# A change to a kernel

A Trainium2 kernel in Tile. Each change is traced through the code before it is run; then its result is given, and at the end why.

## The inputs

From the reference program:

~~~python
D_MODEL = 2048
BATCH = 1
SEQ = 512
DEPTH = 2
D_MIX = D_MODEL
HEAD_DIM = 128
N_HEADS_A = 8
N_HEADS_B = 8
D_A = N_HEADS_A * HEAD_DIM
D_B = N_HEADS_B * HEAD_DIM
IDX_HEADS = 16
IDX_DIM = 64
TOPK_MAX = 256
Q_BLOCK = 128
RET_CHUNK = 128
N_BUCKETS = 32
MAX_EXACT = 16
MAX_DISTANCE = 128
ROPE_BASE = 10000.0
EPS = 1e-6
IN_SIZES = (D_A, HEAD_DIM, HEAD_DIM, D_A, IDX_HEADS * IDX_DIM, IDX_DIM, IDX_HEADS, D_B, D_B, D_B, D_B)
N_IN = 2 * D_A + 2 * HEAD_DIM + IDX_HEADS * IDX_DIM + IDX_DIM + IDX_HEADS + 4 * D_B
kernel_name = "hymba_dsa_retnet_hybrid"
_drawn_inputs = setup_inputs
def setup_inputs(seed: int = 0) -> dict:
    key = jax.random.key(seed)
    ks = jax.random.split(key, 12)
    f32 = jnp.float32
    x = jax.random.normal(ks[0], (BATCH, SEQ, D_MODEL), f32)
    c = jax.random.normal(ks[1], (BATCH, D_MODEL), f32)
    positions = jnp.broadcast_to(jnp.arange(SEQ, dtype=jnp.int32)[None, :], (BATCH, SEQ))
    rel_bias = 0.5 * jax.random.normal(ks[2], (N_BUCKETS, N_HEADS_A), f32)
    norm_gain = 1.0 + 0.05 * jax.random.normal(ks[3], (DEPTH, D_MODEL), f32)
    w_mod = 0.5 * D_MODEL ** -0.5 * jax.random.normal(ks[4], (DEPTH, D_MODEL, 3 * D_MODEL), f32)
    b_mod = 0.02 * jax.random.normal(ks[5], (DEPTH, 3 * D_MODEL), f32)
    w_in = D_MODEL ** -0.5 * jax.random.normal(ks[6], (DEPTH, D_MODEL, N_IN), f32)
    q_norm_gain = 1.0 + 0.05 * jax.random.normal(ks[7], (DEPTH, HEAD_DIM), f32)
    k_norm_gain = 1.0 + 0.05 * jax.random.normal(ks[8], (DEPTH, HEAD_DIM), f32)
    ret_norm_gain = 1.0 + 0.05 * jax.random.normal(ks[9], (DEPTH, D_B), f32)
    w_out = D_MIX ** -0.5 * jax.random.normal(ks[10], (DEPTH, D_MIX, D_MODEL), f32)
    return {"x": x, "c": c, "positions": positions, "rel_bias": rel_bias,
            "norm_gain": norm_gain, "w_mod": w_mod, "b_mod": b_mod, "w_in": w_in,
            "q_norm_gain": q_norm_gain, "k_norm_gain": k_norm_gain,
            "ret_norm_gain": ret_norm_gain, "w_out": w_out}
def setup_inputs(seed=0):
    import zlib
    import numpy as np
    out = dict(_drawn_inputs(seed))
    spreads = {}
    factors = {'rel_bias': 3.762,
     'norm_gain': 2.748,
     'b_mod': 2.718,
     'q_norm_gain': 8.0,
     'k_norm_gain': 8.0,
     'ret_norm_gain': 5.435}
    for name, (base, spread) in spreads.items():
        noise = np.random.default_rng([zlib.crc32(name.encode()), seed]).standard_normal(out[name].shape)
        drawn = base * np.exp(spread * noise) if base else spread * noise
        out[name] = __import__('jax').numpy.asarray(drawn.astype(out[name].dtype))
    for name, factor in factors.items():
        out[name] = (out[name] * factor).astype(out[name].dtype)
    return out
~~~

## The kernel

This version passes the check below. Parts that the changes do not touch are left out, as marked.

~~~python
import math
from collections import deque
from contextlib import ExitStack
import numpy as np
import concourse.bass as bass
import concourse.tile as tile
from concourse import mybir
from concourse._compat import with_exitstack
F32 = mybir.dt.float32
F32R = mybir.dt.float32r
BF = mybir.dt.bfloat16
I32 = mybir.dt.int32
AF = mybir.ActivationFunctionType
OP = mybir.AluOpType
PSUM = bass.MemoryType.PSUM
DRAM = bass.MemoryType.DRAM
AX = mybir.AxisListType
P = 128
T = 512
NB = T // P
D = 2048
KT = D // P
# ... lines 23 to 26 left out
QA, KA, VA, GA, QI, KI, WI, QB, KB, VB, GB = (
    0, 1024, 1152, 1280, 2304, 3328, 3392, 3408, 4432, 5456, 6480)
EPS = 1e-6
NEG = -1e30
REPL = -3e38
TOPK = 128
TI = T - TOPK
GBUFS = 28
QC = 256
W12, W11, W22, S3, S1, S2, S4 = range(7)
SEVEN = [("P1", W11, "B11"), ("P6", S2, "T2"), ("P7", S3, "T3"), ("P5", S1, "T1"),
# ... lines 38 to 44 stand in the diff
        ("E", 0, 2, 6), ("E", 1, 2, 6), ("S", 2), ("E", 2, 2, 8), ("E", 3, 2, 8), ("S", 3),
        ("S", 4), ("E", 6, 4, 12), ("E", 7, 4, 12), ("S", 5), ("E", 4, 3, 12), ("E", 5, 3, 12), ("S", 6), ("S", 7)]
NE = 8
EARLY = [max(it[3] for it in PLAN if it[0] == "E" and it[1] == i) for i in range(NE)]
FREE = (2, 3, 4)
RMOD = 4.0
RBIAS, KBIAS = 6.0, 3
REST = [(0, 2, k) for k in range(16)] + [(1, q, k) for k in range(16) for q in (0, 1)] + [(1, 2, k) for k in range(16)]
# ... lines 53 to 58 left out
def shape_constants():
# ... lines 60 to 67 left out
    for k in range(1, 16):
        thr.append(float(math.ceil(16.0 * 2.0 ** (3.0 * k / 16.0) - 1e-9)))
# ... lines 70 to 80 left out
def laid_out(host):
    cst, dec = shape_constants()
    prm = np.zeros((P, C_ALL - C_END), np.float32)
    def put(c0, rows):
        prm[:, c0 - C_END:c0 - C_END + rows.shape[0]] = rows.T
# ... lines 86 to 95 left out
    seq = [(0, q, k) for k in range(KT) for q in (0, 1)] + REST
    mod = np.stack([host["w_mod"][l][:, q * D + P * k:q * D + P * (k + 1)].T for l, q, k in seq])
    return {"xt": np.ascontiguousarray(host["x"].reshape(T, D).T), "positions": host["positions"].reshape(T),
            "wmod": mod, "w_in": host["w_in"], "w_out": host["w_out"],
            "const": np.concatenate([cst, prm], axis=1), "decay": dec}
class Group:
    def __init__(self, W, cols, kper, kind, nt, act, evac, pool="pj", pre=None, post=None, name="", kr=(0, KT), t0=0):
        self.W, self.cols, self.kper, self.kind, self.nt = W, cols, kper, kind, nt
        self.act, self.evac, self.pool, self.pre, self.post, self.name = act, evac, pool, pre, post, name
        self.N = sum(w for _, w in cols)
        self.k0, self.k1 = kr
        self.t0 = t0
        self.nch = (self.k1 - self.k0) // kper
        self.ps = None
        self.by_ch = {}
@with_exitstack
def hybrid_trunk(ctx, tc, xt, positions, wmod, w_in, w_out, cst_d, dec_d, out):
    nc = tc.nc
    arena = ctx.enter_context(tc.tile_pool(name="arena", bufs=1))
    ring = ctx.enter_context(tc.tile_pool(name="ring", bufs=3))
    gen = ctx.enter_context(tc.tile_pool(name="gen", bufs=GBUFS))
    small = ctx.enter_context(tc.tile_pool(name="small", bufs=1))
    psum = ctx.enter_context(tc.tile_pool(name="psum", bufs=4, space=PSUM))
    dram = ctx.enter_context(tc.tile_pool(name="dram", bufs=1, space=DRAM))
# ... lines 120 to 122 left out
    stt = nc.vector.scalar_tensor_tensor
    tt = nc.vector.tensor_tensor
    ts = nc.vector.tensor_scalar
    dma = nc.sync.dma_start
    adma = nc.scalar.dma_start
    def G(name, dt=F32):
        return gen.tile([P, T], dt, name=name, tag="g")
    def gen_mw(name, dt=F32):
        return gen.tile([P, D], dt, name=name, tag="mw", bufs=MWBUFS)
    def MW():
# ... lines 133 to 138 stand in the diff
        return small.tile([P, n], dt, name=name, tag=tag or name, bufs=bufs)
    def f(a):
        return a.bitcast(F32)
    def transposed(o, i, idn):
        nc.tensor.transpose(o, i, idn)
    cst = sm("cst", C_ALL)
    posi = gen.tile([P, T], I32, name="posi", tag="g")
    dma(cst[:, :C_CAUS], cst_d[:, :C_CAUS])
# ... lines 147 to 150 left out
    eps = sm("eps", 1)
    nc.vector.memset(eps, EPS)
    onesr = sm("onesr", P, dt=F32R)
    zero = sm("zero", P)
    nc.vector.memset(zero, 0.0)
    xs_d = [xt.rearrange("(k p) t -> k p t", p=P), dram.tile([KT, P, T], F32, name="xs1")]
    bias_d = dram.tile([NB, P, HA, T], F32, name="bias_d")
    cs = sm("cs", KT)
    cb = sm("cb", D)
    gqk = [sm(f"gqk{l}", 1) for l in range(DEPTH)]
# ... lines 161 to 164 left out
    MD = [sm(f"md{l}", 3 * KT) for l in range(DEPTH)]
    MB = [sm(f"mb{l}", 3 * KT) for l in range(DEPTH)]
    for l in range(DEPTH):
        b = MB[l][:, :2 * KT].rearrange("p (k a) -> p a k", a=2)
        nc.vector.tensor_copy(b[:, 0], bm(l, 0, KT))
        stt(b[:, 1], bm(l, KT, KT), 1.0, ng(l, 0, KT), op0=OP.add, op1=OP.mult)
        nc.vector.tensor_copy(MB[l][:, 2 * KT:], bm(l, 2 * KT, KT))
    def mod_col(l, q, k):
        n = 2 * k + q if q < 2 else 2 * KT + k
        return MD[l][:, n:n + 1]
    tasks = deque()
    flags = set()
    def spawn(g):
        tasks.append(g)
    def fill(budget):
        spent = 0.0
        for g in list(tasks):
            if spent >= budget:
                break
            while True:
                r = next(g, None)
# ... lines 186 to 191 left out
                    break
    def need(flag):
        n = 0
        while flag not in flags:
            n += 1
            assert n < 10000 and tasks, flag
            fill(1e9)
        if n:
# ... lines 200 to 206 stand in the diff
        row = 2 * ch * P * D + col
        for o, at, gap in ((0, QC, P * D - QC), (2 * QC, 0, P * D + QC)):
# ... lines 209 to 244 stand in the diff
        t = G("wf") if i in FREE else ring.tile([P, 1024], F32, name="wf", tag="wf")
        if g.kind == "7":
            seven_load(t, g, ch)
            wf[i] = t
            return
        v = t[:, :g.kper * g.N].rearrange("p (k n) -> p k n", n=g.N)
        o = 0
        for c0, w in g.cols:
            src = g.W[(g.k0 + ch * g.kper) * P:(g.k0 + (ch + 1) * g.kper) * P, c0:c0 + w]
            dma(v[:, :, o:o + w], src.rearrange("(k p) n -> p k n", p=P))
            o += w
        wf[i] = t
    def split_hi(i):
        g, ch = stream[i]
# ... lines 259 to 263 left out
        act(h[:, :n], wf[i][:, :n], AF.Copy)
        whl[i] = h
    def split_lo(i):
        g, ch = stream[i]
# ... lines 268 to 271 left out
        lo = G("wl", F32R) if i in FREE else ring.tile([P, 1024], F32R, name="wl", tag="wl")
        tt(lo[:, :n], wf.pop(i)[:, :n], f(whl[i][:, :n]), op=OP.subtract)
        whl[i] = (whl[i], lo)
    def ahead(nd, ns, nh=0):
        while st["dma"] < min(nd, len(stream)):
            load_chunk(st["dma"])
            st["dma"] += 1
        while st["hi"] < min(max(ns, nh), len(stream)):
            split_hi(st["hi"])
            st["hi"] += 1
            if st["split"] < ns:
                split_lo(st["split"])
                st["split"] += 1
        while st["split"] < min(ns, len(stream)):
            split_lo(st["split"])
            st["split"] += 1
    def step(budget=3.0, modn=2):
        i = st["i"]
        st["i"] += 1
        g, ch = stream[i]
        first, last = ch == 0, ch == g.nch - 1
        ahead(i + 5, i + 3)
        if g.pre:
            g.pre(ch)
        st["mod"] += modn
        if whl:
# ... lines 298 to 304 stand in the diff
        if g.post:
            g.post(ch)
        if last:
            fill(budget)
            if DEBUG:
                print(i, g.name, [t.__name__ for t in tasks])
    def chunk_mm(i, only=None, late=None):
        g, ch = stream[i]
        if g.ps is None:
            g.ps = [psum.tile([P, T], F32, name=f"pj{n}", tag=g.pool) for n in range(g.nt)]
        end = only is None or only == g.kper - 1
        last = end and ch == g.nch - 1
        wh, wl = whl.pop(i) if end else whl[i]
        for n in range(g.nt):
            for kk in range(g.kper) if only is None else (only,):
                k = g.k0 + ch * g.kper + kk
                ah, al = g.act(k)
                s0, s1 = k == g.k0, k == g.k1 - 1
                if g.kind == "t":
                    o = kk * g.N + n * P
                    q, ah, al = g.ps[n][:, :T - g.t0], ah[:, g.t0:], al[:, g.t0:]
                    mm(q, wh[:, o:o + P], ah, start=s0, stop=False)
                    mm(q, wh[:, o:o + P], al, start=False, stop=False)
                    mm(q, wl[:, o:o + P], ah, start=False, stop=s1)
                else:
                    q = g.ps[n][:, :g.N]
                    o = kk * g.N
                    mm(q, ah[:, n * P:(n + 1) * P], wh[:, o:o + g.N], start=s0, stop=False)
                    mm(q, ah[:, n * P:(n + 1) * P], wl[:, o:o + g.N], start=False, stop=False)
                    mm(q, al[:, n * P:(n + 1) * P], wh[:, o:o + g.N], start=False, stop=s1)
            if last:
                if late is None:
                    g.evac(n, g.ps[n])
                else:
                    late.append((g.evac, n, g.ps[n]))
        if last:
            g.ps = None
    def mod_add(l, q, k, w, lo=0, hi=D):
        init = mpart["t"] if lo else 0.0
        a = mod_col(l, q, k)
        if hi < D:
            a = mpart["t"] = sm("mp", 1, bufs=4)
        if "gate" in state:
            nc.gpsimd.tensor_copy(a, state["gate"])
        nc.vector.tensor_tensor_reduce(w[:, lo:hi], w[:, lo:hi], cb[:, lo:hi], scale=ng(l, k, 1) if q == 1 else 1.0,
                                       scalar=init, op0=OP.mult, op1=OP.add, accum_out=a)
# ... lines 351 to 353 left out
    steps0 = [(b, lo, lo + D // 2) for b in range(4) for lo in (0, D // 2)] + [(b, 0, D) for b in range(4, 2 * KT)]
    m0 = {"load": 0, "add": 0, "mw": 0}
    m0_tile, m0_last = {}, {}
    def mod0_loads(lim=None):
        while m0["load"] < len(steps0):
            n = m0["load"]
            b, lo, hi = steps0[n]
# ... lines 361 to 363 left out
            if lo == 0:
                keys = [("mw", m0["mw"] % MWBUFS)] + [("HP", j) for j in range(b // 4 + 1, KT // 2)]
                free = [k for k in keys if k not in m0_last or m0_last[k] < done - (b < 2 * KT - 4)]
                if not free:
                    break
                k = min(free, key=lambda k: m0_last.get(k, -1))
# ... lines 370 to 372 left out
                else:
                    m0_tile[b] = arena.tile([P, D], F32, name="mw0", tag=f"HP{k[1]}")
                m0_last[k] = b
            dma(m0_tile[b][:, lo:hi], wmod[b][:, lo:hi])
            m0["load"] += 1
    def mod0_add():
        n = m0["add"]
        mod0_loads(n + 1)
        b, lo, hi = steps0[n]
        mod_add(0, b % 2, b // 2, m0_tile[b], lo, hi)
        end = b % 2 == 1 and hi == D
        if end:
            mod_end(0, b - 1, 2)
        m0["add"] += 1
        mod0_loads()
        return b // 2, end, (hi - lo) / D
# ... lines 389 to 398 stand in the diff
        for j, (l, q, k) in enumerate(REST):
            for lo in (0, D // 2):
                load(j + MWBUFS - 1, lo)
                mod_add(l, q, k, tiles[j], lo, lo + D // 2)
                if lo and k == KT - 1 and q:
                    mod_end(l, *((0, 2 * KT) if q == 1 else (2 * KT, KT)))
# ... lines 405 to 410 stand in the diff
        if k % 2 == 0:
            HP[k // 2] = arena.tile([P, 4 * T], F32R, name=name, tag=f"HP{k // 2}")
        o = 2 * T * (k % 2)
        t = HP[k // 2][:, o:o + 2 * T]
        return t[:, :T], t[:, T:]
    def make_h(l, k, xt, rstd, between=None):
        u = G("u")
        hh, hl = HLT(k, "h")
        for c, r in zip(HALF, rstd) if isinstance(rstd, list) else [(slice(0, T), rstd)]:
            stt(u[:, c], xt[:, c], mod_col(l, 1, k), r, op0=OP.mult, op1=OP.mult)
            act(hh[:, c], u[:, c], AF.Identity, bias=mod_col(l, 0, k))
        if between:
            between()
        for c in HALF if isinstance(rstd, list) else [slice(0, T)]:
            stt(hl[:, c], u[:, c], mod_col(l, 0, k), f(hh[:, c]), op0=OP.add, op1=OP.subtract)
        Hh[k], Hl[k] = hh, hl
    def put_y(k, yt):
        hh, hl = HLT(k, "y")
        act(hh, yt, AF.Copy)
        tt(hl, yt, f(hh), op=OP.subtract)
        Hh[k], Hl[k] = hh, hl
    YT = {}
    def put_seven(p, y0, y1):
        a, b = slice(0, QC), slice(QC, 2 * QC)
        hp = arena.tile([P, 4 * T], F32R, name="y", tag=f"HP{p}")
        t13, t24 = G("t13"), G("t24")
        tt(t13[:, a], y0[:, b], y0[:, a], op=OP.subtract)
        tt(t13[:, b], y0[:, b], y1[:, b], op=OP.add)
        tt(t24[:, a], y1[:, b], t13[:, a], op=OP.add)
        tt(t24[:, b], y1[:, a], t24[:, a], op=OP.subtract)
        split = [("B11", y0[:, a], hp, 0, 4 * QC), ("T1", t13[:, a], hp, QC, 5 * QC), (("B21", "B22"), y1, hp, 2 * QC, 6 * QC)]
        e3 = G("e3", F32R)
        split += [("T3", t13[:, b], e3, 0, QC)]
        names = {}
        def put(keys, src, th, oh, tl, ol):
            n = src.shape[-1]
            hi, lo = th[:, oh:oh + n], tl[:, ol:ol + n]
            act(hi, src, AF.Copy)
            tt(lo, src, f(hi), op=OP.subtract)
            for j, key in enumerate(keys):
                c = slice(j * QC, (j + 1) * QC)
                names[key] = hi[:, c], lo[:, c]
        for key, src, t, oh, ol in split:
# ... lines 454 to 459 stand in the diff
    def add_sq(ssq, xt, k):
        if k == 0:
            act(ssq, xt, AF.Square)
        else:
            q = G("sq")
            act(q, xt, AF.Square)
            tt(ssq, ssq, q, op=OP.add)
    wz = sm("wz", P, dt=BF)
    nc.vector.memset(wz, 0.0)
    def warm(n, on=None):
        if n:
            ps = PX("pw")
            if on is not None:
                mm(ps[:, P:P + 1], ones, on, start=True, stop=True)
            for _ in range(n):
                mm(ps[:, :P], wz, wz, start=True, stop=True)
    HALF = (slice(0, T // 2), slice(T // 2, T))
    def rstd_col(pss, n, then=None, tag="px"):
        r = sm("rcol", NB)
        nc.vector.tensor_reduce(r, pss[:, :n].rearrange("p (k j) -> p j k", j=NB), axis=AX.X, op=OP.add)
        act(r, r, AF.Sqrt, bias=eps, scale=1.0 / D)
# ... lines 481 to 483 left out
        state["prb"] = []
        for c in HALF:
            pb = psum.tile([P, T], F32, name="prb", tag=tag)[:, c]
            for j in range(2):
                n = c.start // P + j
                mm(pb[:, j * P:(j + 1) * P], r[:, n:n + 1].to_broadcast([P, P]), ident, start=True, stop=True)
            state["prb"].append(pb)
    def copy_rstd():
        state["rstd"] = G("rstd")
        for c, pb in zip(HALF, state.pop("prb")):
            act(state["rstd"][:, c], pb, AF.Copy)
    X = {}
    state = {}
    def load_x(k):
        X[k] = A(k, "xT")
        dma(X[k], xs_d[0][k])
# ... lines 500 to 503 left out
    def bcast_c(i):
        ps = PX("pc")
        for j in range(4):
            n = 4 * i + j
            mm(ps[:, j * P:(j + 1) * P], cs[:, n:n + 1].to_broadcast([P, P]), ident, start=True, stop=True)
        return ps
    def make_xr(k):
        if "prb" in state:
            for c, pb in zip(HALF, state["prb"]):
                tt(X[k][:, c], X[k][:, c], pb, op=OP.mult)
        else:
            tt(X[k], X[k], state["rstd"], op=OP.mult)
        return X[k]
    def make_h0(k, xr):
        hv = G("hv") if k < HVA else xr
        hh, hl = HLT(k, "h")
        act(hh, xr, AF.Identity, bias=mod_col(0, 0, k), scale=mod_col(0, 1, k))
        if k < HVA:
            ts(hv, xr, mod_col(0, 1, k), mod_col(0, 0, k), op0=OP.mult, op1=OP.add)
# ... lines 523 to 525 left out
        tt(hl, hv, f(hh), op=OP.subtract)
        Hh[k], Hl[k] = hh, hl
        yield
    def start():
# ... lines 530 to 532 left out
        dma(posi, bass.AP(tensor=positions.tensor, offset=positions.offset, ap=[[0, P], [1, T]]))
# ... lines 534 to 558 left out
        pss = psum.tile([P, T], F32, name="prs", tag="pj")
        ssq, col = G("ssq"), 0
# ... lines 561 to 586 left out
        st.update(have=0, t=RMOD, tb=0.0, done=0)
        hgen, xr = {}, {}
# ... lines 589 to 591 left out
        def mod_step():
            if m0["add"] < len(steps0):
                b, lo, hi = steps0[m0["add"]]
                if b % 2 and hi == D:
                    get_xr(b // 2)
                k, end, size = mod0_add()
            else:
                end, size = False, 1
# ... lines 600 to 611 left out
        late, after = [], None
        for i, only, kend, cost in WORK:
# ... lines 614 to 625 left out
            end = only is None or only == stream[i][0].kper - 1
# ... lines 627 to 661 left out
    def pre_l1(ch):
# ... lines 663 to 680 left out
        g.ps = [psum.tile([P, T], F32, name=f"pj{n}", tag=g.pool) for n in range(g.nt)]
        for hf in range(2):
# ... lines 683 to 702 left out
        ts(n, n, magic, None, op0=OP.subtract)
# ... lines 704 to 720 left out
        tt(r, r, n, op=OP.add)
# ... lines 722 to 735 left out
    def bias_parts():
# ... lines 737 to 744 left out
        parts = []
# ... lines 746 to 768 left out
        ps = PX("pb")
# ... lines 770 to 804 left out
    def layer(l):
        W_in, W_out = w_in[l], w_out[l]
        first = l == 0
        L = {}
        def evac_s(j, ps):
# ... lines 810 to 871 left out
        def idx_task(nt):
# ... lines 873 to 875 left out
            for j in range(1, NB):
# ... lines 877 to 884 left out
                for hd in range(2):
                    r = G("relu")
                    act(r[:, :w], pp[hd][:, :w], AF.Relu)
                    c0 = j * 16 + 2 * nt + hd
# ... lines 889 to 934 left out
        def rot_task(g, got):
            hl = {}
            for n in (0, 2, 1, 3):
# ... lines 938 to 940 left out
                hi = A(2 * n, "rh", F32R)
                lo = A(2 * n + 1, "rl", F32R)
# ... lines 943 to 950 left out
        def ret_task(h, q, k):
# ... lines 952 to 965 left out
            S = {}
# ... lines 967 to 973 left out
            def split(ps, d, width):
                s, sh, sl = G("s"), G("sh", F32R), G("sl", F32R)
# ... lines 976 to 1004 left out
            sq = G("rsq")
# ... lines 1006 to 1023 left out
        Y = {}
# ... lines 1025 to 1039 left out
        def rq_task(g, got):
# ... lines 1041 to 1047 left out
            while ("mask", l) not in flags or "bias" not in flags:
                yield 0.0, False
            for n in range(4):
                h = 4 * g + n
                ps = PX("pqt")
                for j in range(NB):
                    transposed(ps[:, j * P:(j + 1) * P], got[j][:, n * P:(n + 1) * P], ident)
                qh = A(h, "qh", F32R)
                ql = A(4 + n, "ql", F32R) if g == 0 else G("ql", F32R)
                act(qh, ps, AF.Copy)
                tt(ql, ps, f(qh), op=OP.subtract)
# ... lines 1059 to 1063 left out
        def att_task(h, qh, ql):
            bt = {}
            for key, js in (("a", (0, 1)), ("b", (2,)), ("c", (3,))):
                t = G("bias")
                o = 0
                for j in js:
                    w = P * (j + 1)
                    dma(t[:, o:o + w], bias_d[j][:, h, :w])
# ... lines 1072 to 1074 left out
            while h > 0 and ("att1", l, h - 1) not in flags:
                yield 0.0, False
            Lt = {}
            def logits(ps, o, j):
                w = max(P * (j + 1), 256)
                qb = slice(j * P, (j + 1) * P)
# ... lines 1081 to 1084 left out
            def soft(j, ps, o):
# ... lines 1086 to 1088 left out
                mx, su = sm("mx", 1, bufs=6), sm("su", 1, bufs=6)
                tt(v, ps[:, o:o + w], v, op=OP.add)
                nc.vector.tensor_tensor_reduce(v, v, L["mask"][j][:, :w], scale=1.0, scalar=-3e38,
                                               op0=OP.add, op1=OP.max, accum_out=mx)
                ts(mx, mx, -1.0, None, op0=OP.mult)
                act(v, v, AF.Exp, bias=mx, accum_out=su)
                nc.vector.reciprocal(su, su)
                Lt[j] = (v, su)
            ps = PX("plg")
            logits(ps, 0, 0)
            logits(ps, 256, 1)
            ps2 = PX("plg")
            logits(ps2, 0, 2)
            soft(0, ps, 0)
            soft(1, ps, 256)
            soft(2, ps2, 0)
            yield 2.5, False
            ps = PX("plg")
            logits(ps, 0, 3)
            soft(3, ps, 0)
# ... lines 1109 to 1115 stand in the diff
                return
            both = (pairs.pop(h), Lt)
            PT = {}
            for n, parts in enumerate((((0, 0), (0, 1)), ((0, 2), (0, 3)), ((1, 2), (1, 3)), ((2, 2), (2, 3)), ((1, 1), (3, 3)))):
                ps = PX("ptr")
                hi, lo = G("pth", F32R), G("ptl", F32R)
                for m, (kt_, j) in enumerate(parts):
                    PT[kt_, j] = (hi, lo, 2 * P * m)
# ... lines 1124 to 1126 left out
                act(hi, ps, AF.Copy)
                tt(lo, ps, f(hi), op=OP.subtract)
# ... lines 1129 to 1131 left out
            ps = [PX("patt"), PX("patt")]
            for half, j0, n in ((0, 0, 2), (0, 1, 1), (1, 0, 2), (1, 1, 2), (1, 2, 2), (1, 3, 1)):
                hi, lo, o = PT[j0, max(2 * half, j0)]
                vb = slice(j0 * P, (j0 + 1) * P)
                dst = ps[half][:, T - 2 * P * n:]
                i = slice(o, o + 2 * P * n)
                last = j0 == 2 * half + 1
                mm(dst, L["VH"][:, vb], hi[:, i], start=j0 == 0, stop=False)
                mm(dst, L["VH"][:, vb], lo[:, i], start=False, stop=False)
                mm(dst, L["VL"][:, vb], hi[:, i], start=False, stop=last)
            for e in range(2):
                y = A(h - 1 + e, "att")
                for half in range(2):
                    act(y[:, 2 * P * half:2 * P * (half + 1)].rearrange("p (b q) -> p b q", q=P),
                        ps[half].rearrange("p (b e q) -> p e b q", e=2, q=P)[:, e], AF.Copy)
                Y[h - 1 + e] = y
                flags.add(("att", l, h - 1 + e))
            yield 0.0, False
        def evac_g(base):
            def ev(n, ps):
                k = base + n
                need(("att", l, k) if k < 8 else ("ret", l, k - 8))
                s = G("silu")
                act(s, ps, AF.Silu)
                tt(Y[k], Y[k], s, op=OP.mult)
# ... lines 1157 to 1163 stand in the diff
                g.ps = {}
                for n, (prod, _, _) in enumerate(SEVEN):
                    t = psum.tile([P, T], F32, name="p7", tag="px" if n < 4 else "pj")
                    own = g.end and prod == "P3"
                    u = psum.tile([P, T], F32, name="p7", tag="pj") if own else t
                    g.ps[prod] = t, [t[:, :QC], u[:, :QC] if own else t[:, QC:]], own
            chs = range(ch, min(ch + 2, g.nch)) if g.end and ch == g.nch - 2 else range(ch, ch + 1)
            parts = [whl.pop(i + d)[2] for d in range(len(chs))]
            last = chs[-1] == g.nch - 1
            for prod, q, b in SEVEN:
                for m in range(2):
                    _, dst, own = g.ps[prod]
                    c = slice(m * P, (m + 1) * P)
                    for part, k in zip(parts, chs):
                        (wh, wl), (bh, bl) = part(q), YT[k][b]
                        stop = k == g.nch - 1 and (own or m == 1)
# ... lines 1180 to 1184 left out
                if last:
                    if prod in g.fin and not own:
                        for m in range(2):
                            seven_fin(g, prod, m)
                    seven_out(g, prod)
            if last:
                g.ps = None
        res = {}
        def xs_of(d, g, i, t):
            k = 4 * g.idx + 2 * i
# ... lines 1195 to 1203 stand in the diff
                        dma(halves(res[i, t]), xs_of(xs_d[l], g, i, t))
            return pre
        def gated(g, i, v):
            for m in range(2):
                c = slice(m * QC, (m + 1) * QC)
                act(v[:, c], v[:, c], AF.Copy, scale=mod_col(l, 2, 4 * g.idx + 2 * i + m))
        def seven_put(g, i, t, v):
            gated(g, i, v)
            if g.end:
                r = res.pop((i, t))
                tt(v, v, r, op=OP.add)
# ... lines 1215 to 1220 stand in the diff
            tt(r, r, v, op=OP.add)
            g.fin[prod] = i, t, r
        def seven_fin(g, prod, m):
            i, t, r = g.fin[prod]
            c = slice(m * QC, (m + 1) * QC)
# ... lines 1226 to 1231 stand in the diff
                u["1"] = G("u1")
                act(u["1"], ps, AF.Copy)
            elif prod == "P6":
                u["2"] = G("u2")
                tt(u["2"], ps, u["1"], op=OP.add)
                if g.end:
                    seven_base(g, "P2", 0, 0, u.pop("1"))
            elif prod == "P7":
                u["3"] = G("u3")
                tt(u["3"], ps, u["2"], op=OP.add)
            elif prod == "P5":
                tt(u["2"], ps, u["2"], op=OP.add)
                v = G("uc")
                tt(v, ps, u["3"], op=OP.add)
                seven_base(g, "P3", 0, 1, u.pop("2"))
                if g.end:
                    seven_base(g, "P4", 1, 0, u.pop("3"))
                seven_put(g, 1, 1, v)
            elif prod not in g.fin:
# ... lines 1251 to 1259 stand in the diff
            def pre(ch):
                if ch == 0:
                    for n in range(4):
# ... lines 1263 to 1286 stand in the diff
            w = [whl.pop(i + d) for d in range(2)]
            nh = T // 2
            state["prb"] = []
            for hf, c in enumerate(HALF):
# ... lines 1291 to 1297 stand in the diff
                        (ah, al), o = hact(kt), kk % 2 * g.N + n * P
                        mm(ps, wh[:, o:o + P], ah[:, c], start=kk == 0, stop=False)
                        mm(ps, wh[:, o:o + P], al[:, c], start=False, stop=False)
                        mm(ps, wl[:, o:o + P], ah[:, c], start=False, stop=kk == 3)
                    t = X[k]
                    stt(t[:, c], ps, mod_col(l, 2, k), t[:, c], op0=OP.mult, op1=OP.add)
                    v = q[n // 2][:, n % 2 * nh:(n % 2 + 1) * nh]
                    act(v, t[:, c], AF.Square)
                    if n < 2:
# ... lines 1307 to 1320 stand in the diff
                if not hf:
                    make_hh(0, 0)
# ... lines 1323 to 1329 stand in the diff
                t = G("part")[:, :w]
                act(t, ps[:, :w], AF.Copy)
                part[key, n] = t
            return ev
        def joined(keys, evac, w, base=0):
            def ev(n, ps):
                t = G("join")[:, :w]
                tt(t, ps[:, :w], part.pop(keys[n]), op=OP.add)
                evac(base + n, t)
            return ev
        if first:
            def more(key, w):
                def ev(n, ps):
                    t = part[key, n]
# ... lines 1344 to 1346 left out
            for it in PLAN:
                only = None
                if it[0] == "S":
                    if ("S", it[1]) not in made:
                        made["S", it[1]] = len(gs)
                        gs.append((S, it[1]))
                    ids = [made["S", it[1]]]
                    only = it[2] if len(it) > 2 else None
                else:
                    _, i, a, b = it[:4]
                    only = it[4] if len(it) > 4 else None
                    if (i, a, b) not in made:
                        cols = [(QI + 256 * i, 256)] if i < 4 else [(QB + P * (i - 4), P), (KB + P * (i - 4), P)]
                        kper = next(k for k in (4, 3, 2) if (b - a) % k == 0)
                        t0 = TOPK if i < 4 else 0
                        g = Group(W_in, cols, kper, "t", 2, hact, (more if a else keep)(i, T - t0), pool="px", name="B", kr=(a, b), t0=t0)
                        made[i, a, b] = [len(gs) + ch for ch in range(g.nch)]
                        gs += [(g, ch) for ch in range(g.nch)]
                    ids = made[i, a, b]
                for i in ids:
                    g, ch = gs[i]
                    k0 = g.k0 + ch * g.kper
                    n = 1 if only is not None else g.kper
                    WORK.append((i, only, k0 + (g.kper if only is None else only + 1), n * (1.85 if g is S else 1.36)))
            seq = [Group(W_in, [(QI + 512 * i, 512)], 2, "t", 4, hact,
                         joined([(2 * i, 0), (2 * i, 1), (2 * i + 1, 0), (2 * i + 1, 1)], evac_qi(4 * i), TI),
                         name="Q3", kr=(EARLY[2 * i], KT), t0=TOPK) for i in range(2)]
        else:
            seq = [S] + [Group(W_in, [(QI + 512 * g, 512)], 2, "t", 4, hact, evac_qi(4 * g), name="QI", t0=TOPK)
                         for g in range(2)]
        seq += [Group(W_in, [(VB + 512 * g, 512)], 2, "tok", 4, hact, evac_vb(g), name="VB") for g in range(2)]
        for g in range(4):
            cols = [(QB + 256 * g, 256), (KB + 256 * g, 256)]
            if first and 4 + 2 * g < NE:
                keys = [(4 + 2 * g, 0), (5 + 2 * g, 0), (4 + 2 * g, 1), (5 + 2 * g, 1)]
                seq.append(Group(W_in, cols, 2, "t", 4, hact, joined(keys, evac_qk(g), T), name="QK",
                                 kr=(EARLY[4 + 2 * g], KT)))
            else:
                seq.append(Group(W_in, cols, 2, "t", 4, hact, evac_qk(g), name="QK"))
# ... lines 1386 to 1407 stand in the diff
        for g in seq:
            gs += [(g, ch) for ch in range(g.nch)]
        return gs
    n0 = None
    WORK = []
    for l in range(DEPTH):
        gs = layer(l)
        stream.extend(gs)
# ... lines 1416 to 1419 left out
    modgen = mod_rest()
    for i in range(NS, len(stream)):
        step(BUD, MODN[i >= n0].get(stream[i][0].name, 0) if not n0 - MX0 <= i < n0 else 0)
    while tasks:
# ... lines 1424 to 1426 left out
def kernel(**inputs):
# ... lines 1428 to 1431 left out
    for name, a in laid_out({n: np.ascontiguousarray(inputs[n]) for n in _INS}).items():
        arrays[f"in_{name}_dram"] = a
        args.append(nc.dram_tensor(f"in_{name}_dram", a.shape, mybir.dt.from_np(a.dtype),
                                   kind="ExternalInput").ap())
    args.append(nc.dram_tensor("out_0_dram", (D, T), F32, kind="ExternalOutput").ap())
# ... lines 1437 to 1439 left out
    return np.ascontiguousarray(r.results[0]["out_0_dram"].T).reshape(1, T, D)
~~~

## The check

Each version is built for the chip and then run in the instruction-level simulator with its race detector on. The run must end, and the outputs must be finite and agree with the reference within bounds. A version can fail by a data race, a semaphore race, a deadlock, NaN or inf, wrong values, a read of memory that it has not written, or a refusal by the build. The simulator fills memory that was never written with NaN and refuses most reads of bytes that still belong to an earlier tile. Tile gives a tile its slot at its first write; tiles of one tag take their slots in the order in which the code first writes them, while other ready work may be reordered; a deadlock over slots is found when the kernel is built. The race detector takes semaphore waits and drains, with what follows from them, as order. Queue order serves between TensorE's matmuls and transposes, except in the row-tile case below; on another engine it does not order a compute instruction's write after an earlier compute instruction's read, whatever the distance. It also counts as data races, when nothing orders them, two engines on one PSUM bank and 32-partition quadrant, reads included; two matmuls from different row tiles of one tiling mode into one bank and quadrant; and two Pool instructions in which different Q7 cores both read or both write the same 16 partitions, the cores being counted from each operand's start partition. A wait on an engine's compute instruction covers its earlier compute instructions. Most reads of SBUF or PSUM bytes last written under another tensor's name are refused, padding included.

## Change 1, to the kernel above

~~~diff
--- before.py
+++ after.py
@@ -38,7 +38,11 @@
          ("P2", W12, "B21"), ("P4", W22, "T4"), ("P3", S4, "B22")]
 BUD = 4.0
 MWBUFS = 2
-MODN = [{"QA": 0.5, "GA": 1.0, "GB": 1.5, "OUT": 1.65}, {"QK": 0.5, "GA": 1.0}]
+NW = 3
+SWAP = NW % 2
+MODN = [{"QK": 0.4, "QA": 1.5, "GA": 2.0, "GB": 2.625, "OUT": 2.5}, {"QK": 0.5, "GA": 1.0}]
+MODSTOP = 42
+RELOAD = {0: (0, 1, 2), 1: (3, 4, 5), 2: (6, 7), 3: (8, 9), 4: (10, 11)}
 DEBUG = False
 PLAN = [("S", 0, 0), ("E", 0, 0, 2, 0), ("S", 0, 1), ("E", 0, 0, 2, 1), ("E", 1, 0, 2),
         ("E", 2, 0, 2), ("E", 3, 0, 2), ("E", 4, 0, 3), ("E", 5, 0, 3), ("S", 1), ("E", 6, 0, 4), ("E", 7, 0, 4),
@@ -133,6 +137,8 @@
         return gen_mw("mw")
     def PX(name):
         return psum.tile([P, T], F32, name=name, tag="px")
+    def PB(name):
+        return psum.tile([P, T], F32, name=name, tag=("px", "pj")[SWAP])
     def A(i, name, dt=F32):
         return arena.tile([P, T], dt, name=name, tag=f"A{i}")
     def sm(name, n, tag=None, bufs=1, dt=F32):
@@ -200,7 +206,7 @@
             print("drained for", flag, n)
     stream = []
     wf, whl = {}, {}
-    st = {"dma": 0, "hi": 0, "split": 0, "i": 0, "mod": 0.0}
+    st = {"dma": 0, "hi": 0, "split": 0, "i": 0, "mod": 0.0, "modn": 0, "modon": False}
     seven = {}
     def seven_load(t, g, ch):
         w, col = g.W, g.cols[0][0]
@@ -209,36 +215,43 @@
             dma(t[:, o:o + 2 * QC].rearrange("p (b c) -> p b c", c=QC),
                 bass.AP(tensor=w.tensor, offset=w.offset + row + at, ap=[[D, P], [gap, 2], [1, QC]]))
     def seven_hi(i):
-        if "sum" not in seven:
-            seven["sum"] = sm("wsum", D, tag="cb")
-        w, s = wf[i], seven["sum"][:, i % 2 * 1024:(i % 2 + 1) * 1024]
+        w = wf[i]
         h = ring.tile([P, 1024], F32R, name="wh", tag="wh")
         act(h[:, :3 * QC], w[:, QC:], AF.Copy)
-        tt(s[:, :2 * QC].rearrange("p (b c) -> p b c", c=QC), w[:, :QC].unsqueeze(1).to_broadcast([P, 2, QC]),
+        big = stream[i][0].l == 1
+        if big:
+            if "sum" not in seven:
+                seven["sum"] = sm("wsum", D, tag="cb")
+            o = i % 2 * 1024
+            s = [seven["sum"][:, o + n * T:o + (n + 1) * T] for n in range(2)]
+        else:
+            s = [G(f"s{n}") for n in range(2)]
+        tt(s[0].rearrange("p (b c) -> p b c", c=QC), w[:, :QC].unsqueeze(1).to_broadcast([P, 2, QC]),
            w[:, 2 * QC:].rearrange("p (b c) -> p b c", c=QC), op=OP.subtract)
-        tt(s[:, 2 * QC:3 * QC], w[:, 2 * QC:3 * QC], s[:, QC:2 * QC], op=OP.subtract)
-        tt(s[:, 3 * QC:], w[:, QC:2 * QC], s[:, 2 * QC:3 * QC], op=OP.subtract)
+        tt(s[1][:, :QC], w[:, 2 * QC:3 * QC], s[0][:, QC:], op=OP.subtract)
+        tt(s[1][:, QC:], w[:, QC:2 * QC], s[1][:, :QC], op=OP.subtract)
         if i % 3 < 2:
             t = gen_mw("ws", F32R)
-            pieces = [(t[:, :1024], t[:, 1024:], slice(0, 1024))]
+            hl = [(t[:, n * T:(n + 1) * T], t[:, 1024 + n * T:1024 + (n + 1) * T]) for n in range(2)]
         else:
-            pieces = [(G("wsh", F32R), G("wsl", F32R), slice(n * T, (n + 1) * T)) for n in range(2)]
-        for sh, _, c in pieces:
-            act(sh, s[:, c], AF.Copy)
-        whl[i] = h, s, pieces
+            hl = [(G("wsh", F32R), G("wsl", F32R)) for n in range(2)]
+        pieces = [(sh, sl, v) for (sh, sl), v in zip(hl, s)]
+        if big and i % 3 < 2:
+            pieces = [(t[:, :1024], t[:, 1024:], seven["sum"][:, o:o + 1024])]
+        for sh, _, v in pieces:
+            act(sh, v, AF.Copy)
+        whl[i] = h, pieces, hl
     def seven_lo(i):
-        h, s, pieces = whl[i]
+        h, pieces, hl = whl[i]
         lo = ring.tile([P, 1024], F32R, name="wl", tag="wl")
         tt(lo[:, :3 * QC], wf.pop(i)[:, QC:], f(h[:, :3 * QC]), op=OP.subtract)
-        for sh, sl, c in pieces:
-            tt(sl, s[:, c], f(sh), op=OP.subtract)
+        for sh, sl, v in pieces:
+            tt(sl, v, f(sh), op=OP.subtract)
         def part(q):
             if q < 3:
                 return h[:, q * QC:(q + 1) * QC], lo[:, q * QC:(q + 1) * QC]
-            c0 = (q - 3) * QC
-            sh, sl, c = next(p for p in pieces if p[2].start <= c0 < p[2].stop)
-            o = c0 - c.start
-            return sh[:, o:o + QC], sl[:, o:o + QC]
+            o = (q - 3) % 2 * QC
+            return tuple(v[:, o:o + QC] for v in hl[(q - 3) // 2])
         whl[i] = h, lo, part
     def load_chunk(i):
         g, ch = stream[i]
@@ -298,7 +311,11 @@
             state["gate"] = f(whl[max(whl)][1][:, :1])
         while st["mod"] >= 1.0:
             st["mod"] -= 1.0
-            next(modgen, None)
+            if st["modon"] or st["modn"] < 2 * MODSTOP:
+                st["modn"] += 1
+                if DEBUG:
+                    print("mod", st["modn"], i, g.name, ch)
+                next(modgen, None)
         if not last:
             fill(budget)
         g.by_ch.get(ch, chunk_mm)(i)
@@ -389,10 +406,15 @@
     def mod_rest():
         tiles = {}
         def load(j, lo):
-            if j < len(REST):
+            if j < len(REST) and (j < MODSTOP or st["modon"]):
                 if lo == 0:
                     tiles[j] = MW()
                 dma(tiles[j][:, lo:lo + D // 2], wmod[2 * KT + j][:, lo:lo + D // 2])
+        def resume():
+            st["modon"] = True
+            for lo in (0, D // 2):
+                load(MODSTOP, lo)
+        state["resume"] = resume
         for j in range(MWBUFS - 1):
             for lo in (0, D // 2):
                 load(j, lo)
@@ -405,6 +427,9 @@
                 yield
             tiles.pop(j)
     modgen = iter(())
+    def mod_on():
+        state["resume"]()
+        st["mod"] = -MODN[0]["OUT"]
     Hh, Hl = {}, {}
     HP = {}
     def HLT(k, name):
@@ -454,6 +479,26 @@
             put((key,) if isinstance(key, str) else key, src, t, oh, t, ol)
         eh, el = A(2 * p, "eh", F32R), A(2 * p + 1, "el", F32R)
         put(("T2", "T4"), t24, eh, 0, el, 0)
+        YT[p] = names
+    def put_both(p, y0, y1):
+        a, b = slice(0, QC), slice(QC, 2 * QC)
+        t13, t24 = G("t13"), G("t24")
+        tt(t13[:, a], y0[:, b], y0[:, a], op=OP.subtract)
+        tt(t13[:, b], y0[:, b], y1[:, b], op=OP.add)
+        tt(t24[:, a], y1[:, b], t13[:, a], op=OP.add)
+        tt(t24[:, b], y1[:, a], t24[:, a], op=OP.subtract)
+        put_y(2 * p, y0)
+        put_y(2 * p + 1, y1)
+        names = {}
+        for k, keys in ((2 * p, ("B11", "B12")), (2 * p + 1, ("B21", "B22"))):
+            for key, c in zip(keys, (a, b)):
+                names[key] = Hh[k][:, c], Hl[k][:, c]
+        for keys, src, hi, lo in ((("T1", "T3"), t13, G("e1", F32R), G("e3", F32R)),
+                                  (("T2", "T4"), t24, A(2 * p, "eh", F32R), A(2 * p + 1, "el", F32R))):
+            act(hi, src, AF.Copy)
+            tt(lo, src, f(hi), op=OP.subtract)
+            for key, c in zip(keys, (a, b)):
+                names[key] = hi[:, c], lo[:, c]
         YT[p] = names
     def hact(k):
         return Hh[k], Hl[k]
@@ -1109,7 +1154,7 @@
             flags.add(("att1", l, h))
             for j in range(NB):
                 v, su = Lt[j]
-                ts(v, v, su, None, op0=OP.mult)
+                act(v, v, AF.Copy, scale=su)
             yield 2.2, False
             if h % 2 == 0:
                 pairs[h + 1] = Lt
@@ -1157,7 +1202,7 @@
             return ev
         def post_seven(ch):
             for p in (ch - 1,) if 0 < ch < 7 else (6, 7) if ch == 7 else ():
-                put_seven(p, Y.pop(2 * p), Y.pop(2 * p + 1))
+                (put_both if first else put_seven)(p, Y.pop(2 * p), Y.pop(2 * p + 1))
         def seven_chunk(i):
             g, ch = stream[i]
             if g.ps is None:
@@ -1195,9 +1240,30 @@
             return d[k:k + 2, :, t * QC:(t + 1) * QC].rearrange("k p c -> p k c")
         def halves(v):
             return v.rearrange("p (k c) -> p k c", c=QC)
-        outv = out.rearrange("(k p) t -> k p t", p=P)
+        outv = xs_d[1] if first else out.rearrange("(k p) t -> k p t", p=P)
+        sq_todo = deque()
+        def squares():
+            while sq_todo:
+                t, v = sq_todo.popleft()
+                c = HALF[t]
+                if not ss:
+                    ss["t"] = G("ssq")
+                s = ss["t"][:, c]
+                if t not in ss:
+                    ss[t] = True
+                    act(s, v[:, :QC], AF.Square)
+                    parts = (1,)
+                else:
+                    parts = (0, 1)
+                q = G("sq")
+                o = QC * parts[0]
+                act(q[:, o:], v[:, o:], AF.Square)
+                for m in parts:
+                    tt(s, s, q[:, m * QC:(m + 1) * QC], op=OP.add)
         def pre_seven(g):
             def pre(ch):
+                if ch == 2:
+                    squares()
                 if ch == g.nch - 3:
                     for i, t in ((0, 0), (0, 1), (1, 0), (1, 1)) if g.end else ((0, 1),):
                         res[i, t] = G("xr")
@@ -1215,6 +1281,8 @@
             else:
                 nc.gpsimd.dma_start(out=halves(v), in_=xs_of(xs_d[l], g, i, t), accum_op=OP.add)
             (dma if g.end else nc.gpsimd.dma_start)(out=xs_of(outv, g, i, t), in_=halves(v))
+            if first:
+                sq_todo.append((t, v))
         def seven_base(g, prod, i, t, v):
             gated(g, i, v)
             r = res.pop((i, t))
@@ -1226,6 +1294,8 @@
             k = 4 * g.idx + 2 * i + m
             stt(r[:, c], g.ps[prod][1][m], mod_col(l, 2, k), r[:, c], op0=OP.mult, op1=OP.add)
             dma(outv[k][:, t * QC:(t + 1) * QC], r[:, c])
+            if first and m:
+                sq_todo.append((t, r))
         def seven_out(g, prod):
             ps, u = g.ps[prod][0], g.u
             if prod == "P1":
@@ -1251,9 +1321,6 @@
                 i, v = (0, u.pop("1")) if prod == "P2" else (1, u.pop("3"))
                 tt(v, ps, v, op=OP.add)
                 seven_put(g, i, 0, v)
-        def post_last(ch):
-            for k in (2 * ch, 2 * ch + 1) if ch < 6 else (12, 13, 14, 15) if ch == 7 else ():
-                put_y(k, Y.pop(k))
         xr = {}
         ss = {}
         def pre_out(g):
@@ -1263,24 +1330,27 @@
                         t = G("xr")
                         dma(t, xs_d[l][4 * g + n])
                         xr[4 * g + n] = t
+                    if g == NW:
+                        mod_on()
+                if g == NW:
+                    if ch == 2:
+                        squares()
+                        if NW == 3:
+                            act(sm("dummy", 1), ss["t"][:, :1], AF.Sqrt)
+                    for k in RELOAD.get(ch, ()):
+                        X[k] = A(k, "xn")
+                        dma(X[k], xs_d[1][k])
             return pre
         def evac_out(g):
             def ev(n, ps):
                 k = 4 * g + n
-                t = A(k, "xn") if first else G("xo")
-                stt(t, ps, mod_col(l, 2, k), xr.pop(k), op0=OP.mult, op1=OP.add)
-                if first:
-                    X[k] = t
-                    if k == 0:
-                        ss["t"] = G("ssq")
-                    if k < KT - 4:
-                        add_sq(ss["t"], t, k)
+                X[k] = A(k, "xn")
+                stt(X[k], ps, mod_col(l, 2, k), xr.pop(k), op0=OP.mult, op1=OP.add)
+                if k < KT - 4:
+                    add_sq(ss["t"], X[k], k)
                     if k == KT - 5:
                         act(sm("dummy", 1), ss["t"][:, :1], AF.Sqrt)
-                    if k < KT - 4:
-                        dma(xs_d[1][k], t)
-                else:
-                    dma(out[k * P:(k + 1) * P, :], t)
+                    dma(xs_d[1][k], X[k])
             return ev
         def out_halves(i):
             g = stream[i][0]
@@ -1291,7 +1361,7 @@
                 q = [G("sq") for _ in range(2)]
                 for n in range(4):
                     k = KT - 4 + n
-                    ps = psum.tile([P, T], F32, name="po", tag=("px", "pj")[hf])[:, :nh]
+                    ps = psum.tile([P, T], F32, name="po", tag=("px", "pj")[hf ^ SWAP])[:, :nh]
                     for kk in range(4):
                         wh, wl = w[kk // 2]
                         kt = KT - 4 + kk
@@ -1307,14 +1377,14 @@
                         tt(ss["t"][:, c], ss["t"][:, c], v, op=OP.add)
                     if hf:
                         dma(xs_d[1][k], t)
-                pss, r = PX("prs"), sm("rcol2", 2, bufs=2)
+                pss, r = PB("prs"), sm("rcol2", 2, bufs=2)
                 for m, v in enumerate((ss["t"][:, c], q[1][:, :nh], q[1][:, nh:])):
                     for j in range(2):
                         mm(pss[:, 2 * m + j:2 * m + j + 1], v[:, j * P:(j + 1) * P], ones[:, :1], start=True, stop=True)
                 nc.vector.tensor_reduce(r, pss[:, :6].rearrange("p (k j) -> p j k", j=2), axis=AX.X, op=OP.add)
                 act(r, r, AF.Sqrt, bias=eps, scale=1.0 / D)
                 nc.vector.reciprocal(r, r)
-                pb = PX("prb")[:, c]
+                pb = PB("prb")[:, c]
                 for j in range(2):
                     mm(pb[:, j * P:(j + 1) * P], r[:, j:j + 1].to_broadcast([P, P]), ident, start=True, stop=True)
                 state["prb"].append(pb)
@@ -1323,7 +1393,7 @@
                     make_hh(1, 0)
             ss.clear()
         gs = []
-        S = Group(W_in, [(KA, 256), (KI, 80)], 2, "tok", 4, hact, evac_s, pre=None if first else pre_l1, name="S")
+        S = Group(W_in, [(KA, 256), (KI, 80)], 2, "tok", 4, hact, evac_s, pool="px" if SWAP and not first else "pj", pre=None if first else pre_l1, name="S")
         part = {}
         def keep(key, w):
             def ev(n, ps):
@@ -1386,22 +1456,20 @@
         seq += [Group(W_in, [(QA + 512 * g, 512)], 2, "tok", 4, hact, evac_qa(g), name="QA") for g in range(2)]
         seq += [Group(W_in, [(GA + 512 * g, 512)], 2, "t", 4, hact, evac_g(4 * g), name="GA") for g in range(2)]
         seq += [Group(W_in, [(GB + 512 * g, 512)], 2, "t", 4, hact, evac_g(8 + 4 * g),
-                      post=(post_last if first else post_seven) if g == 1 else None, name="GB") for g in range(2)]
+                      post=post_seven if g == 1 else None, name=("GB", "GB1")[g]) for g in range(2)]
+        for n in range(NW if first else 4):
+            g = Group(W_out, [(512 * n, 512)], 2, "7", 4, hact, None, name="O7")
+            g.by_ch = {ch: seven_chunk for ch in range(g.nch)}
+            if n == 3:
+                g.by_ch[g.nch - 1] = lambda i: None
+            g.pre = pre_seven(g)
+            g.idx, g.end, g.u, g.fin, g.l = n, n == 3, {}, {}, l
+            seq.append(g)
         if first:
-            seq += [Group(W_out, [(512 * g, 512)], 2, "t", 4, hact, evac_out(g), pre=pre_out(g), name="OUT")
-                    for g in range(4)]
-        else:
-            for n in range(4):
-                g = Group(W_out, [(512 * n, 512)], 2, "7", 4, hact, None, name="O7")
-                g.by_ch = {ch: seven_chunk for ch in range(g.nch)}
-                if n == 3:
-                    g.by_ch[g.nch - 1] = lambda i: None
-                g.pre = pre_seven(g)
-                g.idx, g.end, g.u, g.fin = n, n == 3, {}, {}
-                seq.append(g)
-        if first:
-            seq[-1:] = [Group(W_out, [(1536, 512)], 2, "t", 4, hact, evac_out(3), pre=pre_out(3), name="OUT", kr=(0, KT - 4)),
-                        Group(W_out, [(1536, 512)], 2, "t", 4, hact, None, name="OUT", kr=(KT - 4, KT))]
+            seq += [Group(W_out, [(512 * g, 512)], 2, "t", 4, hact, evac_out(g), pool="px", pre=pre_out(g), name="OUT")
+                    for g in range(NW, 3)]
+            seq += [Group(W_out, [(1536, 512)], 2, "t", 4, hact, evac_out(3), pool=("pj", "px")[SWAP], pre=pre_out(3), name="OUT", kr=(0, KT - 4)),
+                    Group(W_out, [(1536, 512)], 2, "t", 4, hact, None, name="OUT", kr=(KT - 4, KT))]
             seq[-1].by_ch = {0: out_halves, 1: lambda i: None}
         else:
             S.by_ch = {0: s_halves, 1: lambda i: None, 2: lambda i: None}
~~~

### Trace

1. The hunks in order.
- Constants: NW=3, SWAP=1, new layer-0 MODN, MODSTOP=42, RELOAD.
- `PB` gives PSUM tag pj.
- `st` gains `modn` and `modon`.
- `seven_hi`/`seven_lo` use two G tiles in layer 0, and the `cb` tag only when `l == 1`.
- `step` caps the modulation calls, and `load` and `resume` pause and restart them.
- `put_both` writes HP{p}, four G tiles (t13, t24, e1, e3) and A(2p), A(2p+1).
- The softmax scaling moves from Vector to Scalar.
- `squares` uses `sq_todo`; `outv` is xs1 in layer 0.
- `pre_out` reloads X, and `evac_out` is narrowed.
- `out_halves` swaps tags px/pj, and S of layer 1 moves to px.
- The group list has three "7" groups, then OUT over k 0..11, then OUT over k 12..15.

2. Does the modulation stream end before the "ws" tiles need the two mw slots? Layer-0 QK chunks: EARLY is 12 for items 4..7, so 2+2+8+8=20 chunks at 0.4 give 8. QA 16·1.5=24, GA 16·2=32, GB 8·2.625=21. The total is 85, and the cap is 84 calls. REST yields once per half, so 84 calls finish tiles 0..41. At j=41, `load(42, lo)` is refused by `j < MODSTOP`, so no mw tile is left loaded and unread. GB1 has rate 0. The first `seven_hi` comes from `ahead(i + 5, i + 3)` at GB1 chunk 6, after all 84 calls. There is no interleaving on mw.

3. Restart. At OUT chunk 0, `mod_on` loads tile 42 and sets mod to -2.5. The same step adds 2.5, giving 0. The last ws tile was read one step earlier in `seven_chunk`. Layer 1 needs the 96th call, (1,1,15), before `make_hh`. MX0 stands in left-out lines. The old rates gave 48 + 1.65·(32-MX0), and 96 is reached only for MX0 ≤ 2, unless an unseen line catches up. With MX0=2 the new steps are OUT chunks 1..5: 5·2.5=12.5, so 12 calls, 84+12=96. This is exact and enough. `out_halves` runs at n0-2, after them. Layer 1: 0.5 left + 32·0.5 + 16·1 = 32.5 covers the remaining 32 calls, before its own O7.

4. Who owns `cb`? In layer 0 `big` is false, so cb stays for `mod_add`. In layer 1 wsum is first written near the end of GB1, after call 128. `g.l` is set on every "7" group. The operand is not overwritten early.

5. The split algebra. s[0] holds the old columns 0..511 (S1, S2), and s[1] the old 512..1023. `s[1][:, :QC]` subtracts `s[0][:, QC:]`, the same piece as before. `part(q)`: q=3,4 select hl[0], q=5,6 select hl[1], with offset 0 or 256. For i%3<2, hl uses t at nT and 1024+nT. The big case writes t[:, :1024] and t[:, 1024:], which cover the same views. All bytes are written before use.

6. mw slots for ws: three chunks i..i+2 are in flight, of which two have i%3<2. bufs=2 fits. The paired consumption with `g.end` occurs only at n==3, in layer 1.

7. `put_both`: keys B11, B12, B21, B22, T1..T4 are all formed, and SEVEN's needs are met. Is HP{p} free? GB1 chunk ch reads k=2ch, 2ch+1; post at ch writes p=ch-1, and at ch 7 p=6 and 7, after chunk 7's matmuls. Y[12..15] are finished by the evacuation before `g.post`. y0/y1 in A(2p), A(2p+1) are read by t13, t24 and `put_y` before eh/el are first written. This closes.

8. G slots, 28. e1 and e3 for eight p hold 16 through O7. At a group's last chunk: 16, two wsh/wsl pairs 4, ssq 1, xr 1, u1, u2, u3, uc gives 26. At the next group's start: 16, four `sq_todo` tiles, ssq, wsh/wsl 4, s0/s1 2 gives 27. `squares` adds one q when s0/s1 are dead: 26. At OUT chunk 0 the e tiles have no later reader; four xr, four todo tiles and ssq fit easily. During GB1, are attention or retention tasks still holding G? GA's evacuation calls `need(("att", l, k))` for all eight heads, and the attention outputs sit in A0..A7, where the rotary rh/rl tiles stood. Not more than 28 live is indicated.

9. PSUM in O7: 4 px + 3 pj of 4+4. GB1's four pj tiles are evacuated before. OUT(0..11) takes px after the seven tiles are drained. `out_halves` hf=0: `hf ^ SWAP` gives pj; hf=1 gives px. prs and prb take pj, two prb held. With four po read inside the loop, pj never holds more than 3 needed tiles. S in layer 1 takes 4 px, while prb stays in pj. `evac_s` is left out: if it asked for a px tile before the last read of its own ps, a cycle could follow; the printed lines do not show it. QI follows in pj, after prb is copied.

10. `squares`: the first tile for each t writes `s` from its first 256 columns and adds the second; later ones add both. Group 0 appends t=1 (uc), 0 (u1), 0 (u3), and t=1 for fin r. The printed calls give (1,1) t=1, P2 (0,0) t=0, P4 (1,0) t=0, P3 (0,1) t=1. Both halves of ssq are thus initialised. Is the order above right? P2 and P4 pass t=0, so yes. v is squared after the accumulating DMA and Tile orders that read. k 0..11 are covered by the three groups, and k 12..15 by `out_halves`. Group 2 is drained at OUT ch 2.

11. RELOAD: chunks 0..4 load k=0..11 of xs1 into A(k). eh/el are dead by then, and xs1 rows 0..11 are written by DMAs from `seven_put` and `seven_fin`. The DRAM tile is tracked, so the waits are Tile's. X[12..15] are made by `evac_out(3)` with `xr` loaded at ch 0. Every X that `make_hh` needs exists.

12. `act(v, v, AF.Copy, scale=su)`: the Trainium skill's ScalarE page allows a [128,1] pointer scale, in SBUF here. The reciprocal on Vector is ordered by Tile. The operand is legal, and the meaning is unchanged.

13. `state["gate"]` reads `whl[...][1]`, the lo tile for both kinds of chunk once `ahead` has finished both splits. The accumulating DMA goes through gpsimd, as the DMA page requires. No other engine rule is touched. The seven-product form adds only fp32-level rounding ahead of layer 1's top-k, a small value risk.

14. Weighing. No definite fault was met. The riskiest new access is the reuse of the mw slots by ws beside paused modulation tiles, closed by `if j < len(REST) and (j < MODSTOP or st["modon"])` with 85 ≥ 84 calls before GB1. What remains is S on px with the unseen `evac_s`, and rounding at the top-k. The forecast is that the version should pass.

Verdict before the run: it passes the check (chance of passing: 77 in 100).

### Result

The version passed the check.

## Why change 1 passed

A near version read memory that it had not written, or went out of bounds:

~~~text
RuntimeError: Attempt to read data for sbuf tensor md1_90 (id: 16) accessed memory that's uninitialized
~~~

From that version to this one (the hunks that bear on the fault; 14 others are left out):

~~~diff
--- before.py
+++ after.py
@@ -39,5 +39,7 @@
 BUD = 4.0
 MWBUFS = 2
-MODN = [{"QK": 0.625, "QA": 1.0, "GA": 1.75, "GB": 2.5, "OUT": 2.4}, {"QK": 0.5, "GA": 1.0}]
+NW = 3
+SWAP = NW % 2
+MODN = [{"QK": 0.4, "QA": 1.5, "GA": 2.0, "GB": 2.625, "OUT": 2.5}, {"QK": 0.5, "GA": 1.0}]
 MODSTOP = 42
 RELOAD = {0: (0, 1, 2), 1: (3, 4, 5), 2: (6, 7), 3: (8, 9), 4: (10, 11)}
~~~

The tightest point is the count of modulation calls. Each tile of `REST` takes two, and the 32 layer-1 tiles with `q` 0 or 1 end at call 96. `make_hh(0, 0)` in `out_halves` starts layer 1, whose inputs need those columns of `MD[1]`.

The passing rates give 20·0.4 + 16·1.5 + 16·2 + 8·2.625 = 85, capped at `2 * MODSTOP` = 84. After `mod_on`, `"OUT": 2.5` adds 12.5 over chunks 1 to 5 if `MX0` is 2, so 84 + 12 = 96. The value of `MX0` is not printed.

The near version's rates give 20·0.625 + 16 + 16·1.75 + 8·2.5 = 76.5, hence 76 calls, if its groups carry the same names and chunk counts; those hunks are not shown. Seven later steps at 2.4 would add at most 16, making 92. With `MX0` 2 there are five steps, and they give 11 calls, not 12, because 2.4 in floating point lies just below its decimal value and the fifth step ends just under 3.0; that makes 87. Even from a full 84 calls, those five steps would reach only 95. So the last `MD[1]` columns were not accumulated before layer 1 needed them, and the message names `md1_90` as uninitialised. The message does not name the reading instruction; likely it is a layer-1 `mod_col` read. The bias add in `mod_end` is not a candidate, since `mod_end(1, 0, 2 * KT)` is called only once call 96 has written the last of these columns.

The rule comes from the message and the stated check: most reads of memory never written are refused, as this one was. Tile orders a read after writes already traced, but it cannot supply a `next(modgen, None)` that Python had not yet made when it emitted the read. The line that prevents this is `MODN`.

The trace in hindsight. The forecast was right. Step 3 decided it, with step 2's total of 85: it names the 96th call before `make_hh` and reaches 84+12=96.

Step 5 is false in its label: "s[0] holds the old columns 0..511 (S1, S2)". By `W12, W11, W22, S3, S1, S2, S4 = range(7)`, those columns are S3 and S1, and s[1] holds S2 and S4. Its mapping of q to `hl` is right.

Step 14 ranks the mw slots as the riskiest access; the near run shows the thin margin was the unwritten modulation column.

Step 3 rested on the unseen `MX0`, and steps 7, 8 and 9 partly on unseen retention, attention and `evac_s` lines. The pass settles the doubts over `evac_s`, slots and top-k rounding for this check only; a chip run is not run.

To carry over. When a change retunes how often a paced generator is advanced, or pauses it, sum the calls made before each consumer's first read and compare them with the call that writes the last needed column.
